# A change to a kernel

A Trainium2 kernel in raw Bass. Each change is traced through the code before it is run; then its result is given, and at the end why.

## The inputs

From the reference program:

~~~python
D_MODEL = 2048
BATCH = 1
SEQ = 256
DEPTH = 1
CHUNK = 64
N_META = 16
Q_BLOCK = 128
N_BRANCH = 2
BRANCH_WIDTH = D_MODEL // 2
HD_A = 128
H_A = BRANCH_WIDTH // HD_A
KV_A = H_A // 2
ROT_A = HD_A // 4
H_IDX = D_MODEL // 128
D_IDX = 64
ROT_IDX = D_IDX // 4
TOPK_MAX = 256
DK_B = 128
H_B = BRANCH_WIDTH // DK_B
DV_B = BRANCH_WIDTH // H_B
ROPE_THETA = 500000.0
EPS = 1e-6
SPLIT_SIZES = (H_A * HD_A, KV_A * HD_A, KV_A * HD_A, BRANCH_WIDTH,
               H_IDX * D_IDX, D_IDX, H_IDX,
               H_B * DK_B, H_B * DK_B, H_B * DV_B, BRANCH_WIDTH,
               N_BRANCH * D_MODEL)
N_IN = sum(SPLIT_SIZES)
GRID_W = 64
CTX_LEN = 256
D_MIX = D_MODEL
HEAD_DIM = 128
NA_WIDTH = D_MIX // 2
NA_HEADS = NA_WIDTH // HEAD_DIM
NA_KH = 8
NA_KW = 16
FN_WIDTH = D_MIX // 4
FN_GROUPS = 4
FN_GROUP_DIM = FN_WIDTH // FN_GROUPS
HY_WIDTH = D_MIX - NA_WIDTH - FN_WIDTH
HY_ORDER = 2
HY_BANDS = 16
HY_EMB = 1 + 2 * HY_BANDS
HY_FILTER_HIDDEN = 64
HY_FAST_DECAY = 0.3
def setup_inputs(seed=0):
    out = dict(first_inputs(seed))
    for name, value in second_inputs(seed + 1).items():
        if name != "x":
            out[name + "_2"] = value
    return out
def setup_inputs(seed=0):
    import zlib
    import numpy as np
    out = dict(_drawn_inputs(seed))
    spreads = {}
    factors = {'hgrn_lb_logits': 8.0,
     'norm_g': 4.465,
     'q_norm_g': 8.0,
     'k_norm_g': 8.0,
     'idx_k_norm_g': 8.0,
     'hgrn_out_norm_g': 21.387,
     'norm1_g_2': 39.354,
     'norm2_g_2': 38.294,
     'na_rpb_2': 200.0,
     'hy_conv_b_2': 200.0,
     'hy_b1_2': 8.0,
     'hy_b2_2': 8.0,
     'hy_freq_2': 8.0,
     'hy_bias_2': 37.088,
     'mix_norm_g_2': 200.0,
     'ffn_conv_b_2': 54.655,
     'final_norm_g_2': 20.584}
    for name, (base, spread) in spreads.items():
        noise = np.random.default_rng([zlib.crc32(name.encode()), seed]).standard_normal(out[name].shape)
        drawn = base * np.exp(spread * noise) if base else spread * noise
        out[name] = jnp.asarray(drawn.astype(out[name].dtype))
    for name, factor in factors.items():
        out[name] = (out[name] * factor).astype(out[name].dtype)
    return out
~~~

## The kernel

This version passes the check below. Parts that the changes do not touch are left out, as marked.

~~~python
import concourse.bass as bass
from concourse import mybir
from contextlib import ExitStack
import numpy as np
D = 2048
KT = D // 128
SEQ = 256
META = 16
T = META + SEQ
TOPK = 64
EPS = 1e-6
NEG = -1e30
# ... lines 13 to 16 left out
RING = 4
MEM = 544
# ... lines 19 to 22 left out
V_QN, V_KN, V_ON, V_LB, V_FCB, V_FCW2 = 240, 241, 242, 243, 259, 303
V_FCW0, V_FCW1, V_IK, V_END = 347, 391, 435, 436
PHASES = [("FB", "Tall", 4), ("QB", "Tx", 4), ("IB", "Tall", 4), ("QI", "Tx", 4), ("K", "K", 1), ("KA", "Tall", 2),
          ("QA", "Tx", 4), ("VA", "Tall", 2), ("ZB", "Tx", 4), ("ZA", "Tx", 4), ("GA", "Tx", 8), ("GB", "Tx", 8),
          ("E", "BR", 8), ("F", "T", 8),
          ("G", "T", 4), ("H", "N2", 4), ("IH", "T", 6), ("IF", "T", 2), ("J", "N2", 4), ("IQ", "T", 8),
          ("OA", "T8", 8), ("OB", "T8", 8),
          ("L", "T", 44), ("M0", "DN", 11), ("M1", "DN", 11)]
U0, NU, UNITS, C0, CHUNK = {}, {}, [], [], []
for _n, _k, _c in PHASES:
    U0[_n] = len(UNITS)
    NU[_n] = _c
    for _i in range(_c):
        C0.append(len(CHUNK))
        CHUNK += [(len(UNITS), _q) for _q in range(2 if _k == "T8" else 4)]
        UNITS.append((_n, _k, _i))
# ... lines 39 to 44 stand in the diff
ADA_PE, ADA_AT, ADA_SLOT, ADA_HALF, ADA_SUM = 32, {}, {}, {}, {}
def ada_tile_at(u, off, sum_at=None):
    n = len(ADA_SLOT)
    pair = CHUNK[C0[u]:C0[u + 1]][-1][1] == 1
    ADA_AT[u + pair, 0 if pair else 1] = n
    ADA_SLOT[n] = C0[u] + off
    if n >= ADA_PE:
        ADA_HALF[C0[u] + off] = n, 0
        ADA_HALF[C0[u] + off + 1] = n, 1
        ADA_SUM[n] = (sum_at, sum_at + 1024) if isinstance(sum_at, int) else sum_at
for _u in range(1, 33):
    ada_tile_at(_u, -1)
for _n in ("GB", "E"):
    for _u in (0, 1, 2, 4, 5, 6):
        ada_tile_at(U0[_n] + _u, -2, 2048)
for _u in range(0, 8, 2):
    ada_tile_at(U0["F"] + _u, -2, 20480)
for _u in range(8):
    ada_tile_at(U0["G"] + _u, -2, 24320)
for _u in range(1, 8):
    ada_tile_at(U0["IH"] + _u, -2, 10240)
ada_tile_at(U0["J"], -2, 4096)
for _u in (2, 3):
    ada_tile_at(U0["J"] + _u, -2, 6144)
for _u in (1, 2, 3):
    ada_tile_at(U0["IQ"] + _u, -2, 8192)
for _u in (4, 5, 6, 7):
    ada_tile_at(U0["IQ"] + _u, -2, (21504, 20480))
for _u in range(0, 14, 2):
    ada_tile_at(U0["OA"] + _u, -2, (21504, 20480))
for _u in range(1, 32, 2):
    ada_tile_at(U0["L"] + _u, -2, 22528)
# ... lines 77 to 85 left out
for _u, (_n, _k, _i) in enumerate(UNITS):
    for _h in range((C0[_u + 1] - C0[_u]) // 2):
# ... lines 88 to 90 left out
        if (_u, _h) in ADA_AT:
            ENTRY["ada", ADA_AT[_u, _h]] = len(RELEASE)
            _n = ADA_AT[_u, _h]
# ... lines 94 to 98 left out
PL_AT, _k = {}, 0
# ... lines 100 to 118 left out
def evacuated(u, p):
    return (u - p) // 2 + 1 if u >= p else 0
def program(nc, A, out):
# ... lines 122 to 126 left out
    with ctx:
        top = [MEM]
        def at(name, shape, offset, dt=F32):
            return nc.alloc_sbuf_tensor_at(name, shape, dt, offset=4 * offset)
        def sb(name, shape, dt=F32):
            t = at(name, shape, top[0], dt)
            top[0] += -(-int(np.prod(shape[1:])) // 8) * 8
            return t
        sems = {}
        def S(name):
            if name not in sems:
                sems[name] = ctx.enter_context(nc.semaphore(name))
            return sems[name]
        raw = [sb(f"raw{i}", [128, RW]) for i in range(RING)]
        whi = [sb(f"whi{i}", [128, CW], F32R) for i in range(4)]
        wlo = [sb(f"wlo{i}", [128, CW], F32R) for i in range(4)]
        phi = sb("phi", [128, KT, T], F32R)
        plo = sb("plo", [128, KT, T], F32R)
        base = top[0]
        arena = sb("arena", [128, 29496])
        r_hi = at("r_hi", [128, KT, T], base + 18576, F32R)
        r_lo = at("r_lo", [128, KT, T], base + 22928, F32R)
        y_hi = at("y_hi", [128, KT, 256], base + 12288, F32R)
        y_lo = at("y_lo", [128, KT, 256], base + 23696, F32R)
        c_hi = at("c_hi", [128, KT, 256], base + 4096, F32R)
        c_lo = at("c_lo", [128, KT, 256], base + 8192, F32R)
        o_hi = at("o_hi", [128, 8, 256], base + 25856, F32R)
# ... lines 154 to 159 stand in the diff
        ptmp = sb("ptmp", [128, 2, T])
        stat = sb("stat", [128, 64])
        small = sb("small", [128, 128])
        modL = sb("modL", [128, 96])
        modC = sb("modC", [128, 32])
        gains = sb("gains", [128, 48])
        cst = sb("cst", [128, 16, 32])
        ones32 = sb("ones32", [128, 32])
        ps = [ctx.enter_context(nc.psum_tensor(f"ps{i}", [128, 512], F32)) for i in range(8)]
        def R(a, *shape):
            n = int(np.prod(shape))
            v = arena[:, a:a + n]
            return v.rearrange("p (a b) -> p a b", a=shape[0]) if len(shape) == 2 else v
        def RA(a, *shape):
            return R(21300 + a, *shape)
        def rx(v, n):
            return v.rearrange("p (a b) -> p a b", a=n)
# ... lines 177 to 179 left out
        q_b, z_b = R(0, 2048), R(0, 2048)
# ... lines 181 to 185 left out
        gates = R(4096, 2, 4096)
# ... lines 187 to 189 left out
        q_i, o_a = R(18576, 2048), R(18576, 2048)
        v_b = R(20624, 3, 1024)
        z_a = R(20624, 2048)
# ... lines 193 to 210 left out
        L, P, PT = R(13920, 2, T), R(14464, 4, T), R(15552, 2, 384)
        sqq = [R(15104, 512), R(15616, 512), R(27824, 512), R(14592, 512)]
        rq, rqs = small[:, 108:124], small[:, 72:88]
        x1T = R(0, KT, 256)
# ... lines 215 to 221 left out
        kcT = R(12288, 8 * 256)
# ... lines 223 to 233 left out
        fT, y2f = R(20480, 1024), R(20480, 2, 512)
# ... lines 235 to 243 left out
        qkT = R(4096, 16 * 256)
# ... lines 245 to 247 left out
        Uraw = R(25856, 48, 64)
        flip, kcol = R(28928, 128), R(29056, 64)
        scr_n = R(4096, 1024)
# ... lines 251 to 257 stand in the diff
        w_br = A["w_branch"].rearrange("l b (kt p) n -> p (l b kt) n", p=128)
        w_o = A["w_out"].rearrange("l (kt p) n -> p (l kt) n", p=128)
        w_ada = A["ada_w_2"].rearrange("l (kt p) n -> p (l kt) n", p=128)
# ... lines 261 to 264 left out
        def chunk_of(c):
            u, q = CHUNK[c]
            w = 576 if UNITS[u][1] == "K" else CW
            e = ENTRY["w", u, q // 2]
            return u, q, w, e, raw[e % RING][:, w * (q % 2):w * (q % 2) + w]
        def slots(first, last=None):
            last = last or first
            return range(START[first], C0[U0[last] + NU[last]])
        def wait_evacs(eng, u):
            for p in range(2):
                eng.wait_ge(S(f"gemm_free{p}"), evacuated(u, p))
# ... lines 276 to 291 left out
        def _(sp):
            sp.dma_start(cols[:, :], A["vecT"]).then_inc(S("vec_in"), 16)
# ... lines 294 to 301 left out
            def load(src, u, c, k0=0):
                for h in range((C0[u + 1] - C0[u]) // 2):
                    e = ENTRY["w", u, h]
                    slot_free(e)
                    dst = rx(raw[e % RING][:, :], 8)
                    if e == 0:
                        for k in (0, 4):
                            sp.dma_start(dst[:, k:k + 4, :], src[:, k:k + 4, c:c + UC]).then_inc(S("loaded0" if k else "first_in"), 16)
                            load_x(3 if k else 2)
                    else:
                        sp.dma_start(dst, src[:, k0 + 8 * h:k0 + 8 * h + 8, c:c + UC]).then_inc(S(f"loaded{e % RING}"), 16)
# ... lines 313 to 371 left out
            for i in range(4):
                load(w_in2, U0["G"] + i, 1024 + UC * i)
                if i == 1:
                    sp.wait_ge(S("pl_lo"), 32)
                    sp.wait_ge(S("ada_sum"), 1)
                    for dst, src in ((w3[0:64, :], A["hy_w3_2"].rearrange("a k n -> (a k) n")), (kF, A["k_F"]), (kG, A["k_G"]),
                                     (win, A["k_win"]), (bias_row[0:1, :], A["hy_bias_2"].rearrange("a b n -> a (b n)"))):
                        sp.dma_start(dst, src).then_inc(S("fil_in"), 16)
# ... lines 380 to 407 left out
            for i in range(44):
                load(w_up, U0["L"] + i, FF * (i % 2) + UC * (i // 2))
                if i == 4:
                    sp.wait_ge(S("mm"), START["L"])
# ... lines 412 to 424 left out
        def _(pool):
# ... lines 426 to 433 left out
        def _(act):
# ... lines 435 to 439 left out
            def chain(ins):
                n_chain[0] += 1
                ins.then_inc(S("act_chain"), 1)
                act.wait_ge(S("act_chain"), n_chain[0])
            def hi(c):
# ... lines 445 to 451 left out
                nc.scalar.activation(whi[c % 4][:, 0:w], src, ACT.Copy).then_inc(S("split_hi"), 1)
            def down_hi(u):
                i = u - U0["M0"]
                if i < 11:
                    wait_evacs(act, U0["L"] + min(4 * i + 3, 43))
                if i >= 2:
                    act.wait_ge(S("mm"), C0[u - 1])
                k = 4 * (u % 2)
                nc.scalar.activation(dhi[:, k:k + 4, :], rx(actT[:, 1024 * (i % 11):1024 * (i % 11) + 1024], 4), ACT.Copy)\
                    .then_inc(S("dn_hi"), 1)
# ... lines 462 to 471 stand in the diff
                for t in range(2):
                    c = nc.scalar.activation(dst[:, t, UC * i:UC * i + UC], ps[2 * p + t][:, 0:UC], ACT.Copy)
                c.then_inc(S(f"gemm_free{p}"), 1)
            def evacuate(u):
                name, _, i = UNITS[u]
                p = u % 2
                if name == "QB":
                    if i == 0:
                        act.wait_ge(S("pl_lo"), 16)
                    ev_T(u, q_b[:, 512 * i:512 * i + 512], 256)
                elif name in ("IB", "VA"):
                    k = 2 * i + (8 if name == "VA" else 0)
                    act.wait_ge(S("mm"), C0[u + 1])
# ... lines 485 to 490 left out
                    c.then_inc(S(f"gemm_free{p}"), 1)
                elif name == "QI":
                    ev_T(u, q_i[:, 512 * i:512 * i + 512], 256)
                elif name == "K":
                    act.wait_ge(S("mm"), C0[u + 1])
                    nc.scalar.activation(kiT[:, :], ps[2 * p][:, 0:T], ACT.Copy)
                    nc.scalar.activation(wiT[0:16, :], ps[2 * p + 1][0:16, 0:256], ACT.Copy).then_inc(S(f"gemm_free{p}"), 1)
                elif name == "KA":
                    ev_T(u, k_a[:, 2 * T * i:2 * T * i + 2 * T], T)
                elif name == "QA":
                    act.wait_ge(S("mm"), C0[u + 1])
# ... lines 502 to 505 left out
                    for h in range(2):
                        nc.scalar.activation(sqq[i][:, 256 * h:256 * h + 256], ps[2 * p + h][:, 0:256], ACT.Square).then_inc(S("x_sq"), 1)
                        c = nc.scalar.activation(q_a[:, 512 * i + 256 * h:512 * i + 256 * h + 256], ps[2 * p + h][:, 0:256], ACT.Copy,
                                                 scale=cols[:, V_QN:V_QN + 1])
                    c.then_inc(S(f"gemm_free{p}"), 1)
# ... lines 511 to 531 left out
                elif name == "IH":
                    if i >= 2:
                        act.wait_ge(S("hy_tp"), 2 * i - 2)
                    act.wait_ge(S("mm"), C0[u + 1])
                    for h in range(2):
                        j = 2 * i + h
                        nc.scalar.activation(cv[:, j % 4, :], ps[2 * p + h][:, 0:256], ACT.Identity,
                                             scale=cols[:, V_HCW + 12 + j:V_HCW + 13 + j], bias=cols[:, V_HCB + j:V_HCB + j + 1])\
                            .then_inc(S("cv_mid"), 1)
                elif name == "IF":
                    if i == 0:
                        act.wait_ge(S("fil"), 4)
                    ev_T(u, fT[:, 512 * i:512 * i + 512], 256)
                elif name == "IQ":
                    if i == 0:
                        act.wait_ge(S("ys"), 4)
                    if i == 1:
# ... lines 549 to 570 stand in the diff
                dst, k = (v_b, n) if n < 8 else (v_a, n - 8)
                act.wait_ge(S("vt_tp"), n + 1)
                nc.scalar.activation(dst[0:META, 0, 128 * k:128 * k + 128], ps[6][0:META, 0:128], ACT.Copy)
                nc.scalar.activation(dst[:, 1:3, 128 * k:128 * k + 128], rx(ps[6][:, 128:384], 2), ACT.Copy).then_inc(S("vt_tok"), 1)
            def slot(c):
                u, q = CHUNK[c]
                name, _, i = UNITS[u]
                if q == 0 and u + 1 < len(UNITS) and UNITS[u + 1][1] == "DN":
                    down_hi(u + 1)
# ... lines 580 to 589 stand in the diff
                        act.wait_ge(S("ada_mm"), CLOSE[k][1] + 1)
                    else:
                        act.wait_ge(S("ada_sum"), k - 1)
                    act.wait_ge(S("ada_tp"), k)
                    nc.scalar.activation(ada_rows[k], ps[7][:, :], ACT.Copy).then_inc(S("ada_copied"), 1)
            def silu(z):
                nc.scalar.activation(z, z, ACT.Silu).then_inc(S("z_silu"), 1)
            def recurrence(s):
# ... lines 598 to 600 left out
                if s == S_SIG:
                    wait_evacs(act, U0["FB"] + 3)
# ... lines 603 to 607 left out
                if s == S_QB:
                    wait_evacs(act, U0["QB"] + 3)
                    nc.scalar.activation(q_b, q_b, ACT.Silu).then_inc(S("hg_q"), 1)
# ... lines 611 to 617 left out
                if s == S_KD + 1:
                    act.wait_ge(S("kd_diff"), 1)
                    nc.scalar.activation(KD, KD, ACT.Exp, scale=-1.0).then_inc(S("kd_exp"), 1)
                h = s - S_KDT
                if 0 <= h < 8:
# ... lines 623 to 626 left out
                    nc.scalar.activation(KDT[:, h % 2, 128:256], ps[4 + h % 2][:, 128:256], ACT.Copy).then_inc(S("kd_t"), 1)
# ... lines 628 to 633 left out
                if 0 <= g < 4:
                    act.wait_ge(S("hg_mean"), g + 1)
                    nc.scalar.activation(ort[:, 512 * g:512 * g + 512], ps[6][:, :], ACT.Sqrt, bias=epsc).then_inc(S("hg_root"), 1)
# ... lines 637 to 641 left out
            def attention(s):
# ... lines 643 to 647 left out
                if 0 <= c < NNORM and not odd:
# ... lines 649 to 652 left out
                    nc.scalar.activation(rt[:, c % 2, 0:w], ps[4][:, 0:w], ACT.Sqrt, bias=epsc).then_inc(S("nk_root"), 1)
# ... lines 654 to 672 left out
                if 0 <= b < 16:
# ... lines 674 to 677 left out
                    nc.scalar.activation(PT[:, b % 2, 128:384], ps[6][:, 128:384], ACT.Copy).then_inc(S("at_pt"), 1)
                if s == S_Y:
                    wait_evacs(act, U0["ZB"] + 3)
                    silu(z_b)
                if s == S_Y + 1:
                    wait_evacs(act, U0["ZA"] + 3)
                    silu(z_a)
                q = s - S_Y - 2
                if 0 <= q < 4:
# ... lines 687 to 690 left out
                    nc.scalar.activation(y_hi[:, k:k + 4, :], rx(y, 4), ACT.Copy).then_inc(S("y_hi_set"), 1)
            def raw_planes(g):
                act.wait_ge(S(f"x_in{g}"), 16)
                for kt in range(4 * g, 4 * g + 4):
                    nc.scalar.activation(r_hi[:, kt, :], xT[:, kt, :], ACT.Copy, scale=cols[:, V_NG + kt:V_NG + kt + 1]).then_inc(S("raw_hi"), 1)
# ... lines 696 to 713 left out
            for i in range(2):
                nc.scalar.activation(cst[:, :, i], cols[:, V_C + 16 * i:V_C + 16 * i + 16], ACT.Silu).then_inc(S("cst_set"), 1)
            for c in slots("FB", "GB"):
                slot(c)
                u, q = CHUNK[c]
                if c == 3:
                    act.wait_ge(S("x_mean"), 1)
                    nc.scalar.activation(root0, ps[4][:, 0:T], ACT.Sqrt, scale=128.0 / D, bias=epsc).then_inc(S("x_root"), 1)
                for kt in PL_AT.get(c - 1, []):
                    act.wait_ge(S("pl_tmp"), kt + 1)
                    nc.scalar.activation(phi[:, kt, :], xT[:, kt, :], ACT.Copy).then_inc(S("pl_hi"), 1)
                if (u, q) in TURN_AT:
                    tokens_of(TURN_AT[u, q])
                if c == S_QN + 1:
                    act.wait_ge(S("x_mean"), 2)
                    nc.scalar.activation(rq, ps[6][:, 0:16], ACT.Sqrt, bias=epsc).then_inc(S("x_root"), 1)
                if u == U0["K"] + 1 and q == 0:
                    act.wait_ge(S("wi_tp"), 1)
                    nc.scalar.activation(wi[:, :, :], rx(ps[6][:, 0:32], 2), ACT.Copy, scale=16 ** -0.5 * 64 ** -0.5).then_inc(S("wi_set"), 1)
                recurrence(c)
                attention(c)
            wait_evacs(act, U0["GB"] + 7)
            def context(s):
                g = s - S_CQ
                if 0 <= g < 4:
                    if g == 0:
                        act.wait_ge(S("x_in0"), 32)
                    if g >= 2:
                        act.wait_ge(S("sq_add"), g - 1)
                    nc.scalar.activation(rx(sq_c[:, min(g, 1), :], 4), ctxT[:, 4 * g:4 * g + 4, :], ACT.Square).then_inc(S("x_sq"), 1)
                if s == S_CQ + 8:
                    act.wait_ge(S("x_mean"), 3)
                    nc.scalar.activation(rootc, ps[4][:, 0:256], ACT.Sqrt, scale=128.0 / D, bias=epsc).then_inc(S("x_root"), 1)
                kt = s - S_CX
                if 0 <= kt < 16:
# ... lines 749 to 751 left out
                    nc.scalar.activation(c_hi[:, kt, :], ctxT[:, kt, :], ACT.Identity, bias=modC[:, kt:kt + 1]).then_inc(S("pl_hi"), 1)
            def squares(s, k, first, sqx, total):
                u, q = CHUNK[s]
                i = u - U0[first] - 1
                if q == 0 and 0 <= i < 8:
                    act.wait_ge(S(f"gemm_free{(u - 1) % 2}"), evacuated(u - 1, (u - 1) % 2))
# ... lines 758 to 760 left out
            def root(k, dst):
                act.wait_ge(S("res_mean"), k + 1)
                nc.scalar.activation(dst, ps[6][:, 0:256], ACT.Sqrt, scale=128.0 / D, bias=epsc).then_inc(S("res_root"), 1)
            def stream_hi(k, kt, shift):
                act.wait_ge(S("res_tmp"), 16 * k + kt + 1)
                nc.scalar.activation(phi[:, kt, 0:256], ptmp[:, kt % 2, 0:256], ACT.Identity, bias=shift).then_inc(S("res_hi"), 1)
            def filters(s):
                for i, (src, dst) in enumerate(((hid0, hid0), (hid, hid))):
                    if s == S_SIN + 2 + 4 * i:
                        act.wait_ge(S("sin_arg"), i + 1)
                        nc.scalar.activation(dst[0:64, :], src[0:64, :], ACT.Sin).then_inc(S("sin"), 1)
                for o in range(2):
                    m = s - S_FIL - 9 * o - 4
                    if 0 <= m < 4:
                        n = 4 * o + m
                        act.wait_ge(S("ks_m"), n + 1)
                        nc.scalar.activation(Ksp[o][:, m, :], ps[4 + m % 2][:, :], ACT.Copy).then_inc(S("ksp"), 1)
                    if m == 4:
                        act.wait_ge(S("ks_mm"), o + 1)
                        act.wait_ge(S("ksp"), 4 * o + 4)
                        nc.scalar.activation(Ksp[o][0:1, 2, :], ps[4][0:1, :], ACT.Copy).then_inc(S("nyq"), 1)
            def tokens_of_hyena(n):
# ... lines 783 to 785 left out
                nc.scalar.activation(u_tok[:, :, 128 * n:128 * n + 128], rx(ps[6][:, 0:256], 2), ACT.Copy).then_inc(S("hy_tok"), 1)
            def row_norm(i, src, n, scr):
# ... lines 788 to 790 left out
                nc.scalar.activation(stat[:, 20 + k:21 + k], stat[:, k:k + 1], ACT.Sqrt, scale=1.0 / n, bias=epsc).then_inc(S("row_root"), 1)
            def mixes(s):
# ... lines 793 to 806 left out
                if 0 <= t < 2:
                    act.wait_ge(S("fl_mm"), t + 1)
                    nc.scalar.activation(y2f[:, t, :], ps[6 + t][:, :], ACT.Copy).then_inc(S("fl_out"), 1)
# ... lines 810 to 817 left out
            def pair_hi(g, kt, dst, bank):
# ... lines 819 to 823 left out
                for j in range(2):
                    nc.scalar.activation(ptmp2[:, 256 * j:256 * j + 256], ps[bank][:, 256 * j:256 * j + 256], ACT.Copy,
                                         scale=cols[:, V_MIX + kt + j:V_MIX + kt + j + 1]).then_inc(S("mix_tmp"), 1)
                act.wait_ge(S("mix_tmp"), 2 * g + 2)
                nc.scalar.activation(dst, rx(ptmp2, 2), ACT.Copy).then_inc(S("mix_hi"), 1)
            def neighbourhood(s):
# ... lines 830 to 838 left out
                if b is not None:
# ... lines 840 to 844 left out
                    nc.scalar.activation(PT2[:, b % 2, :], ps[6][:, :], ACT.Copy).then_inc(S("at_pt"), 1)
# ... lines 846 to 850 left out
                    row_norm(4 + t, y2a[:, t, :], 1024, scr_n)
            for c in slots("E", "OB"):
                slot(c)
                u, q = CHUNK[c]
                i = u - U0["E"]
                if i < 8 and q == 1:
                    g = gates[:, :, 512 * i:512 * i + 512]
                    nc.scalar.activation(g, g, ACT.Sigmoid).then_inc(S("g_sig"), 1)
                if 1 <= i <= 8 and q == 0:
                    act.wait_ge(S("merged"), i)
                    nc.scalar.activation(phi[:, 2 * i - 2:2 * i, 0:256], rx(gates[:, 0, 512 * i - 512:512 * i], 2), ACT.Copy)\
                        .then_inc(S("y_hi_set"), 1)
                context(c)
                squares(c, 0, "F", sqx_f, sum_f)
                if c == START["G"] + 3:
                    root(0, root1)
                if 0 <= c - S_X1 - 1 < 16:
                    kt = c - S_X1 - 1
                    stream_hi(0, kt, modL[:, kt:kt + 1])
# ... lines 870 to 879 left out
            for c in slots("L", "M1"):
                slot(c)
                kt = c - START["L"] - 8
                if 0 <= kt < 16:
                    act.wait_ge(S("x2_tp"), kt + 1)
                    nc.scalar.activation(x2[:, :, 128 * kt:128 * kt + 128], rx(ps[4 + kt % 2][:, 0:256], 2), ACT.Copy).then_inc(S("x2_set"), 1)
# ... lines 886 to 890 left out
            for t in range(2):
# ... lines 892 to 894 left out
                nc.scalar.activation(stat[:, 35 + t:36 + t], stat[:, 15 + t:16 + t], ACT.Sqrt, scale=1.0 / D, bias=epsc).then_inc(S("rms_last"), 1)
        @block.vector
        def _(dve):
# ... lines 898 to 902 left out
            def chain(ins):
                n_chain[0] += 1
                ins.then_inc(S("dve_chain"), 1)
                dve.wait_ge(S("dve_chain"), n_chain[0])
# ... lines 907 to 909 left out
            def lo(c):
# ... lines 911 to 924 left out
            def first_planes(s):
                for kt in PL_AT.get(s - 2, []):
                    dve.wait_ge(S("pl_hi"), kt + 1)
                    v.tensor_tensor(plo[:, kt, :], xT[:, kt, :], phi[:, kt, :].bitcast(F32), ALU.subtract).then_inc(S("pl_lo"), 1)
# ... lines 929 to 932 left out
            def forget(u, i):
# ... lines 934 to 937 left out
                dve.wait_ge(S("mm"), C0[u + 1])
                for h in range(2):
                    m = v.tensor_tensor(f_flat[:, T * (2 * i + h):T * (2 * i + h) + T], ps[2 * p + h][:, 0:T], inv0, ALU.mult)
                m.then_inc(S(f"gemm_free{p}"), 1)
            def ada_half(c):
                if c not in ADA_HALF:
                    return
                n, half = ADA_HALF[c]
# ... lines 946 to 952 left out
                elif n == CLOSE[3][0]:
                    dve.wait_ge(S("mm"), START["F"])
# ... lines 955 to 965 left out
                else:
                    dve.wait_ge(S("ada_acc"), ada_done(n) - 3 + half)
                    t = v.scalar_tensor_tensor(total, x, by, R(ADA_SUM[n - 1][half], 1024), ALU.mult, ALU.add)
                t.then_inc(S("ada_acc"), 1)
            def modulation(k):
# ... lines 971 to 980 left out
                if sec == SC1:
                    v.scalar_tensor_tensor(gains[:, 0:16], modL[:, 16:32], 1.0, cols[:, V_N1:V_N1 + 16], ALU.add, ALU.mult).then_inc(S("gains_set"), 1)
                    v.scalar_tensor_tensor(gains[:, 16:32], modC[:, 16:32], 1.0, cols[:, V_N1:V_N1 + 16], ALU.add, ALU.mult).then_inc(S("gains_set"), 1)
                if sec == SC2:
                    v.scalar_tensor_tensor(gains[:, 32:48], modL[:, 64:80], 1.0, cols[:, V_N2:V_N2 + 16], ALU.add, ALU.mult).then_inc(S("gains_set"), 1)
            def merge(u, i):
                p = u % 2
                dve.wait_ge(S("mm"), C0[u + 1])
                dve.wait_ge(S("g_sig"), i + 1)
                for h in range(2):
                    ga = gates[:, 0, 256 * (2 * i + h):256 * (2 * i + h) + 256]
                    gb = gates[:, 1, 256 * (2 * i + h):256 * (2 * i + h) + 256]
                    v.tensor_tensor(ga, ga, ps[2 * p + h][:, 0:256], ALU.mult)
                    m = v.tensor_tensor(gb, gb, ps[2 * p + h][:, 256:512], ALU.mult)
                m.then_inc(S(f"gemm_free{p}"), 1)
                dve.wait_ge(S(f"gemm_free{p}"), evacuated(u, p))
                v.tensor_tensor(gates[:, 0, 512 * i:512 * i + 512], gates[:, 0, 512 * i:512 * i + 512],
                                gates[:, 1, 512 * i:512 * i + 512], ALU.add).then_inc(S("merged"), 1)
            def resid(u, i):
                p = u % 2
# ... lines 1001 to 1017 stand in the diff
                for h in range(2):
                    j = 2 * i + h
                    dve.wait_ge(S("cv_mid"), j + 1)
                    v.scalar_tensor_tensor(cv[:, j % 4, 1:256], ps[2 * p + h][:, 0:255], cols[:, V_HCW + j:V_HCW + j + 1],
                                           cv[:, j % 4, 1:256], ALU.mult, ALU.add).then_inc(S("cv_left"), 1)
                for h in range(2):
                    j = 2 * i + h
                    dve.wait_ge(S("cv_left"), j + 1)
                    v.scalar_tensor_tensor(cv[:, j % 4, 0:255], ps[2 * p + h][:, 1:256], cols[:, V_HCW + 24 + j:V_HCW + 25 + j],
# ... lines 1027 to 1051 stand in the diff
                if q == 0 and u + 1 < len(UNITS) and UNITS[u + 1][1] == "DN":
                    down_lo(u + 1)
                if c + 4 < CHUNKS:
                    lo(c + 4)
                if c + 1 == C0[u + 1]:
                    if name == "FB":
                        forget(u, i)
                    elif name == "E":
                        merge(u, i)
                    elif name == "F":
                        resid(u, i)
                    elif name in ("OA", "OB"):
# ... lines 1064 to 1071 stand in the diff
            l0, l1 = cols[:, V_LB:V_LB + 8], cols[:, V_LB + 8:V_LB + 16]
            def halves(t, m):
                return t.rearrange("p (n two m) -> p n two m", two=2, m=m)
# ... lines 1075 to 1102 left out
            def recurrence(s):
# ... lines 1104 to 1155 left out
                if s == S_KD + 3:
                    dve.wait_ge(S("b_exp"), 1)
                    v.tensor_tensor(Qt, q_b, dist, ALU.mult).then_inc(S("q_in"), 1)
# ... lines 1159 to 1171 left out
            scale = 128 ** -0.5
            def attention(s):
# ... lines 1174 to 1176 left out
                if 0 <= c < NNORM and not odd:
                    chunk, w, sh, _, gain, _ = rope_of(c)
# ... lines 1179 to 1343 left out
            def spectrum(o, m):
                K = Ksp[o]
# ... lines 1346 to 1427 left out
            for c in slots("E", "OB"):
                slot(c)
                i = CHUNK[c][0] - U0["E"]
                if 1 <= i <= 8 and CHUNK[c][1] == 1:
                    dve.wait_ge(S("y_hi_set"), 4 + i)
                    v.tensor_tensor(plo[:, 2 * i - 2:2 * i, 0:256], rx(gates[:, 0, 512 * i - 512:512 * i], 2),
                                    phi[:, 2 * i - 2:2 * i, 0:256].bitcast(F32), ALU.subtract).then_inc(S("y_lo_set"), 1)
# ... lines 1435 to 1488 left out
                dve.wait_ge(S("rms_last"), t + 1)
                chain(v.reciprocal(stat[:, 55 + t:56 + t], stat[:, 35 + t:36 + t]))
                v.scalar_tensor_tensor(x2[:, t, :], x2[:, t, :], stat[:, 55 + t:56 + t], fgb, ALU.mult, ALU.mult).then_inc(S("final"), 1)
# ... lines 1492 to 1497 stand in the diff
                p = u % 2
                pe.wait_ge(S("split_lo"), c + 1)
                if kind == "DN":
# ... lines 1501 to 1503 left out
                elif q == 0 and u >= 2:
                    pe.wait_ge(S(f"gemm_free{p}"), (u - p) // 2)
                wh, wl = whi[c % 4], wlo[c % 4]
                xh, xl = {"E": (y_hi, y_lo), "G": (c_hi, c_lo), "H": (c_hi, c_lo)}.get(name, (phi, plo))
                if name == "FB":
# ... lines 1509 to 1511 left out
                if kind in ("Tall", "Tx", "T", "T8", "K", "BR"):
                    cc = {"Tall": slice(0, T), "Tx": slice(META, T), "K": slice(0, T)}.get(kind, slice(0, 256))
                    n = 144 if kind == "K" else UC
                    for h in range(2):
                        m = 16 if kind == "K" and h == 1 else 128
                        if kind == "K" and h == 1:
                            cc = slice(META, T)
                        w = cc.stop - cc.start
                        b = 256 * (q // 2) if kind == "BR" else 0
                        o = ps[2 * p + h][0:m, b:b + w]
                        for k4 in range(4):
                            kt = 4 * q + k4
                            k = slice(n * k4 + 128 * h, n * k4 + 128 * h + m)
                            if u == 0 and h == 0:
                                pe.wait_ge(S("raw_lo"), kt + 1)
                            st, en = kt == 0, c + 1 == C0[u + 1] and k4 == 3
# ... lines 1528 to 1536 stand in the diff
                        for nb in range(2):
                            o = ps[(4 if name == "M0" else 0) + 2 * t + nb][:, :]
                            k = slice(512 * nb, 512 * nb + 512)
                            xk = dhi[:, kd, 128 * t:128 * t + 128]
                            yk = dlo[:, kd, 128 * t:128 * t + 128]
                            st, en = i == 0 and q == 0, i == 10 and q == 3
                            mm(o, xk, wh[:, k], start=st, stop=False)
                            mm(o, yk, wh[:, k], start=False, stop=False)
                            l = mm(o, xk, wl[:, k], start=False, stop=en)
# ... lines 1546 to 1591 left out
            def to_tokens(n):
                u = (U0["IB"] if n < 8 else U0["VA"] - 4) + n // 2
                pe.wait_ge(S(f"gemm_free{u % 2}"), evacuated(u, u % 2))
# ... lines 1595 to 1653 left out
            def attention(s):
                c, odd = (s - S_NK) // 2, (s - S_NK) % 2
                if 1 <= c <= 13 and not odd:
                    chunk, w, _, _, _, pm = rope_of(c - 1)
# ... lines 1658 to 1891 left out
            for c in slots("E", "OB"):
                u, q = CHUNK[c]
                name, _, i = UNITS[u]
# ... lines 1895 to 1940 left out
def constants():
    f = np.float32
    K = {"k_id": np.eye(128, dtype=f)}
# ... lines 1944 to 1981 left out
    F = np.concatenate([c, s], 1)
    K["k_F"] = np.ascontiguousarray(F.reshape(2, 128, 512).transpose(1, 0, 2)).astype(f)
    G = 2 * F.T / 512
# ... lines 1985 to 1992 left out
    L = 256
# ... lines 1994 to 2045 left out
~~~

## The check

Each version is built for the chip and then run in the instruction-level simulator with its race detector on. The run must end, and the outputs must be finite and agree with the reference within bounds. A version can fail by a data race, a semaphore race, a deadlock, NaN or inf, wrong values, a read of memory that it has not written, or a refusal by the build. The simulator fills memory that was never written with NaN and refuses most reads of bytes that still belong to an earlier tile.

## Change 1, to the kernel above

~~~diff
--- before.py
+++ after.py
@@ -39,6 +39,11 @@
 CHUNKS = len(CHUNK)
 C0.append(CHUNKS)
 START = {_n: C0[U0[_n]] for _n in U0}
+PAIRED = ("QB", "QI", "ZB", "ZA", "GA", "GB", "F", "G", "IF", "IQ", "OA", "OB", "L")
+LOW_OUT = {}
+for _u, (_n, _k, _i) in enumerate(UNITS):
+    if _n in PAIRED and _n not in ("F", "OA", "OB"):
+        LOW_OUT[_u] = len(LOW_OUT) + 1
 FF = 5632
 SECTIONS = 6
 SH1, SC1, G1, SH2, SC2, G2 = range(SECTIONS)
@@ -154,6 +159,7 @@
         o_lo = [at("o_lo0", [128, 4, 256], base + 27904, F32R), at("o_lo1", [128, 4, 256], base + 17408, F32R)]
         dhi = at("dhi", [128, 8, 256], base + 24576, F32R)
         dlo = at("dlo", [128, 8, 256], base + 26624, F32R)
+        region = at("region", [128, base + 29496 - MEM], MEM, F32R)
         ident = sb("ident", [128, 128])
         mean1 = sb("mean1", [128, 128])
         cols = sb("cols", [128, V_END])
@@ -251,7 +257,7 @@
         x2 = R(16384, 2, D)
         g2b, fgb = R(20480, D), R(22528, D)
         actT = R(4096, 44 * 256)
-        cgt = R(15360, 2, 256)
+        cgt, gsum = R(15360, 2, 256), R(15872, 2, 256)
         t_out, scr_x = R(0, 512), R(1024, 1024)
         ada_rows = [ada_row] * 3 + [R(28296, 512)] * 2 + [R(28672, 512)]
         w_in = A["w_in"].rearrange("l (kt p) n -> p (l kt) n", p=128)
@@ -462,10 +468,11 @@
             epsc = small[:, 0:1]
             def ev_T(u, dst, n):
                 p = u % 2
+                pair = UNITS[u][0] in PAIRED
                 act.wait_ge(S("mm"), C0[u + 1])
                 for h in range(2):
-                    c = nc.scalar.activation(dst[:, n * h:n * h + n], ps[2 * p + h][:, 0:n], ACT.Copy)
-                c.then_inc(S(f"gemm_free{p}"), 1)
+                    c = nc.scalar.activation(dst[:, n * h:n * h + n], ps[2 * p + h][:, 256 * pair:256 * pair + n], ACT.Copy)
+                c.then_inc(S("low_out" if pair else f"gemm_free{p}"), 1)
             def ev_N(u, dst, i):
                 p = u % 2
                 act.wait_ge(S("mm"), C0[u + 1])
@@ -549,22 +556,27 @@
                         act.wait_ge(S("ada_acc"), ada_done(HOP_IQ))
                     k = 2048 * (i % 2) + 512 * (i // 2)
                     ev_T(u, qkT[:, k:k + 512], 256)
+                elif name == "L":
+                    if i % 2:
+                        ev_T(u, actT[:, 256 * (i - 1):256 * (i - 1) + 512], 256)
+                    else:
+                        ev_T(u, gsum[:, :, :].rearrange("p a b -> p (a b)"), 256)
                 elif name == "J":
                     if i == 0:
                         act.wait_ge(S("ada_acc"), ada_done(HOP_J))
                     ev_N(u, v2, i)
-            def glu_mid(u):
-                p = u % 2
+            def glu(c):
+                u, q = CHUNK[c]
                 i = u - U0["L"]
-                if i % 2 == 0:
-                    act.wait_ge(S("mm"), C0[u + 1])
+                if UNITS[u][0] != "L" or i % 2 == 0:
+                    return
+                if q == 1:
+                    wait_evacs(act, u - 1)
                     for h in range(2):
-                        if u - 1 >= U0["L"]:
-                            act.wait_ge(S(f"gemm_free{1 - p}"), evacuated(u - 1, 1 - p))
-                        nc.scalar.activation(cgt[:, h, :], ps[2 * p + h][:, 0:256], ACT.Identity,
-                                             scale=cols[:, V_FCW1 + i + h:V_FCW1 + i + h + 1],
-                                             bias=cols[:, V_FCB + i + h:V_FCB + i + h + 1]).then_inc(S("cv_mid"), 1)
-                else:
+                        nc.scalar.activation(cgt[:, h, :], gsum[:, h, :], ACT.Identity,
+                                             scale=cols[:, V_FCW1 + i - 1 + h:V_FCW1 + i + h],
+                                             bias=cols[:, V_FCB + i - 1 + h:V_FCB + i + h]).then_inc(S("cv_mid"), 1)
+                if q == 3:
                     act.wait_ge(S("cv_all"), 12 + i + 1)
                     nc.scalar.activation(cgt[:, :, :], cgt[:, :, :], ACT.Gelu_apprx_tanh).then_inc(S("gelu"), 1)
             def tokens_of(n):
@@ -580,10 +592,8 @@
                 if c + 4 < CHUNKS:
                     hi(c + 4)
                 if c + 1 == C0[u + 1]:
-                    if name == "L":
-                        glu_mid(u)
-                    else:
-                        evacuate(u)
+                    evacuate(u)
+                glu(c)
                 if c in CLOSE_AT:
                     k = CLOSE_AT[c]
                     if k < 2:
@@ -1001,17 +1011,59 @@
                 dve.wait_ge(S("mm"), C0[u + 1])
                 if i % 4 == 0:
                     dve.wait_ge(S("xt_in"), 16 + 4 * i)
-                for h in range(2):
-                    c = x1T[:, 2 * i + h, :]
-                    m = v.tensor_tensor(c, c, ps[2 * p + h][:, 0:256], ALU.add)
+                for half in range(2):
+                    for h in range(2):
+                        c = x1T[:, 2 * i + h, :]
+                        m = v.tensor_tensor(c, c, ps[2 * p + h][:, 256 * half:256 * half + 256], ALU.add)
+                    if half == 0:
+                        chain(m)
                 m.then_inc(S(f"gemm_free{p}"), 1)
             def resid2(u, i):
                 p = u % 2
                 dve.wait_ge(S("mm"), C0[u + 1])
+                for half in range(2):
+                    for h in range(2):
+                        kt = 2 * i + h
+                        c = x1T[:, kt, :]
+                        m = v.scalar_tensor_tensor(c, ps[2 * p + h][:, 256 * half:256 * half + 256],
+                                                   modL[:, 16 * G1 + kt:16 * G1 + kt + 1], c, ALU.mult, ALU.add)
+                    if half == 0:
+                        chain(m)
+                m.then_inc(S(f"gemm_free{p}"), 1)
+            def add_high(u):
+                name, _, i = UNITS[u]
+                p = u % 2
+                w = 512 * i
+                if name == "QB":
+                    dst = q_b[:, w:w + 512]
+                elif name == "QI":
+                    dst = q_i[:, w:w + 512]
+                elif name == "ZB":
+                    dst = z_b[:, w:w + 512]
+                elif name == "ZA":
+                    dst = z_a[:, w:w + 512]
+                elif name == "GA":
+                    dst = gates[:, 0, w:w + 512]
+                elif name == "GB":
+                    dst = gates[:, 1, w:w + 512]
+                elif name == "G":
+                    dst = kcT[:, w:w + 512]
+                elif name == "IF":
+                    dst = fT[:, w:w + 512]
+                elif name == "IQ":
+                    k = 2048 * (i % 2) + 512 * (i // 2)
+                    dst = qkT[:, k:k + 512]
+                elif i % 2:
+                    dst = actT[:, 256 * (i - 1):256 * (i - 1) + 512]
+                else:
+                    dst = gsum[:, :, :].rearrange("p a b -> p (a b)")
+                dve.wait_ge(S("low_out"), LOW_OUT[u])
                 for h in range(2):
-                    kt = 2 * i + h
-                    c = x1T[:, kt, :]
-                    m = v.scalar_tensor_tensor(c, ps[2 * p + h][:, 0:256], modL[:, 16 * G1 + kt:16 * G1 + kt + 1], c, ALU.mult, ALU.add)
+                    m = v.tensor_tensor(dst[:, 256 * h:256 * h + 256], dst[:, 256 * h:256 * h + 256], ps[2 * p + h][:, 0:256], ALU.add)
+                if name == "L" and i % 2:
+                    chain(m)
+                    dve.wait_ge(S("gelu"), i // 2 + 1)
+                    m = v.tensor_tensor(dst, dst, cgt[:, :, :].rearrange("p a b -> p (a b)"), ALU.mult)
                 m.then_inc(S(f"gemm_free{p}"), 1)
             def convolve(u, i):
                 p = u % 2
@@ -1027,25 +1079,18 @@
                                            cv[:, j % 4, 0:255], ALU.mult, ALU.add).then_inc(S("cv_all"), 1)
                 dve.wait_ge(S("cv_all"), 2 * i + 2)
                 dve.sem_inc(S(f"gemm_free{p}"), 1)
-            def glu(u, i):
-                p = u % 2
-                if i % 2 == 0:
+            def glu(c):
+                u, q = CHUNK[c]
+                i = u - U0["L"]
+                if UNITS[u][0] == "L" and i % 2 == 1 and q == 2:
                     for h in range(2):
-                        dve.wait_ge(S("cv_mid"), 12 + i + (h + 1))
-                        v.scalar_tensor_tensor(cgt[:, h, 1:256], ps[2 * p + h][:, 0:255], cols[:, V_FCW0 + i + h:V_FCW0 + i + h + 1],
+                        dve.wait_ge(S("cv_mid"), 12 + i - 1 + (h + 1))
+                        v.scalar_tensor_tensor(cgt[:, h, 1:256], gsum[:, h, 0:255], cols[:, V_FCW0 + i - 1 + h:V_FCW0 + i + h],
                                                cgt[:, h, 1:256], ALU.mult, ALU.add).then_inc(S("cv_left"), 1)
                     for h in range(2):
-                        dve.wait_ge(S("cv_left"), 12 + i + (h + 1))
-                        v.scalar_tensor_tensor(cgt[:, h, 0:255], ps[2 * p + h][:, 1:256], cols[:, V_FCW2 + i + h:V_FCW2 + i + h + 1],
+                        dve.wait_ge(S("cv_left"), 12 + i - 1 + (h + 1))
+                        v.scalar_tensor_tensor(cgt[:, h, 0:255], gsum[:, h, 1:256], cols[:, V_FCW2 + i - 1 + h:V_FCW2 + i + h],
                                                cgt[:, h, 0:255], ALU.mult, ALU.add).then_inc(S("cv_all"), 1)
-                    dve.wait_ge(S("cv_all"), 12 + i + 2)
-                    dve.sem_inc(S(f"gemm_free{p}"), 1)
-                else:
-                    dve.wait_ge(S("gelu"), i // 2 + 1)
-                    dve.wait_ge(S("mm"), C0[u + 1])
-                    for h in range(2):
-                        m = v.tensor_tensor(actT[:, 256 * (i - 1) + 256 * h:256 * (i - 1) + 256 * h + 256], cgt[:, h, :], ps[2 * p + h][:, 0:256], ALU.mult)
-                    m.then_inc(S(f"gemm_free{p}"), 1)
             def slot(c):
                 u, q = CHUNK[c]
                 name, _, i = UNITS[u]
@@ -1064,8 +1109,9 @@
                         resid2(u, i)
                     elif name == "IH":
                         convolve(u, i)
-                    elif name == "L":
-                        glu(u, i)
+                if q == 0 and u - 1 in LOW_OUT:
+                    add_high(u - 1)
+                glu(c)
                 k = CLOSE_AT.get(c - 2)
                 if k is not None and CLOSE[k][2] != G2:
                     modulation(k)
@@ -1492,6 +1538,15 @@
         @block.tensor
         def _(pe):
             mm = nc.tensor.matmul
+            PHI = base - 2 * KT * T
+            PLANES = {"FB": (base + 18576, base + 22928, T), "E": (base + 12288, base + 23696, 256), "G": (base + 4096, base + 8192, 256)}
+            PLANES["H"] = PLANES["G"]
+            def both(name, kt, first, w):
+                hi, lo, n = PLANES.get(name, (PHI, PHI + KT * T, T))
+                a, b = hi + n * kt + first, lo + n * kt + first
+                if name == "OA":
+                    a, b = base + 25856 + 256 * kt, (base + 27904 if kt < 4 else base + 17408) + 256 * (kt % 4)
+                return bass.AP(region, a - MEM, [[region.shape[1], 128], [b - a, 2], [1, w]])
             def chunk(c):
                 u, q = CHUNK[c]
                 name, kind, i = UNITS[u]
@@ -1528,9 +1583,18 @@
                             if kind == "BR":
                                 st, en = kt % 8 == 0, kt % 8 == 7
                             xk, yk = xh[:, k4 if name == "OA" else kt, cc], xl[:, k4 if name == "OA" else kt, cc]
-                            mm(o, wh[:, k], xk, start=st, stop=False)
-                            mm(o, wh[:, k], yk, start=False, stop=False)
-                            l = mm(o, wl[:, k], xk, start=False, stop=en)
+                            if name in PAIRED:
+                                pair = rx(ps[2 * p + h][:, :], 2)
+                                if not en:
+                                    mm(pair, wh[:, k], both(name, kt, cc.start, w), start=st, stop=False)
+                                    l = mm(o, wl[:, k], xk, start=False, stop=False)
+                                else:
+                                    mm(o, wl[:, k], xk, start=False, stop=False)
+                                    l = mm(pair, wh[:, k], both(name, kt, cc.start, w), start=False, stop=True)
+                            else:
+                                mm(o, wh[:, k], xk, start=st, stop=False)
+                                mm(o, wh[:, k], yk, start=False, stop=False)
+                                l = mm(o, wl[:, k], xk, start=False, stop=en)
                 elif kind == "DN":
                     kd = 4 * p + q
                     for t in range(2):
~~~

### Trace

1. The hunks in order.
- Top: adds `PAIRED` and `LOW_OUT` (unit to running count).
- Memory: `region`, an F32R alias from `MEM` to the arena's end, and `gsum = R(15872, 2, 256)`.
- ACT `ev_T`: for paired units copies PSUM columns 256..511 and increments `low_out`, no longer `gemm_free{p}`.
- ACT `evacuate`: gains an "L" branch. `glu_mid` becomes `glu(c)`, run at q 1 and 3 of odd L units.
- ACT `slot`: always `evacuate(u)`, then `glu(c)`.
- DVE `resid` and `resid2`: add both bank halves with a `chain` between them.
- DVE `add_high`: adds PSUM columns 0..255 to the SBUF copy and increments `gemm_free{p}`.
- DVE `glu(c)`: reads `gsum` at q 2.
- DVE `slot`: calls `add_high(u - 1)` at q 0 of the next unit.
- PE: `both` builds a two-plane moving operand, and paired matmuls write a whole 512-column bank.

2. Does `both` address the right bytes? `phi` and `plo` each take 16*272 = 4352 words, a multiple of 8, and `base` is taken just after them, so `PHI = base - 8704` is `phi` and `PHI + 4352` is `plo`. For QB, kt 3, first = 16: a = PHI + 816 + 16, and b is 4352 further on. For G: a = base+4096+256kt, and b is 4096 further, matching `c_hi` and `c_lo`. For OA, kt 4: a = base+26880, b = base+17408, step -9472, inside the partition row and inside 16 bits. Dim 0 steps `region.shape[1]`, one row of `region`, and the later dims stay within it, as the Trainium skill's SBUF page requires. The planes' offsets hold. `xh` for OA is set in left-out lines.

3. Are the PSUM flags right? The first matmul of a paired unit (kt 0) is the pair with `start=True` over all 512 columns. The `wl` product then accumulates into `o`, columns 0..255. On the last kt the `wl` product goes first and the pair stops the group. The Trainium skill's PSUM page gives the whole bank as the zero region, and the only start there is the first matmul. The result is low = wh*hi + wl*hi, high = wh*lo. Their sum is the old value. 512 fp32 columns are one bank. Closed.

4. Do the two evacuations overlap wrongly? ACT waits `mm >= C0[u + 1]`, copies the high half, and the second copy increments `low_out`. DVE waits `low_out >= LOW_OUT[u]` before reading the bank and `dst`. ACT visits units in index order, and `LOW_OUT` is numbered in the same order, so QB+0 gives 1, QB+3 gives 4, QI+0 gives 5. PE may rewrite the bank only after `gemm_free{p}`, now from DVE. Each VectorE add has one PSUM input. No unordered pair shows here.
`resid`: the first half's second add is chained before the second half rereads `c`; the first add precedes it on VectorE's FIFO queue.

5. The L phase. `gsum` covers 15872..16383, after `cgt` (15360..15871) and before `x2` at 16384. L+0: ACT copies into `gsum` at q 3, and DVE adds at q 0 of L+1. ACT waits `wait_evacs(act, u - 1)` at q 1 and writes `cgt`; DVE works on it at q 2 after `cv_mid >= 12 + 0 + 1` and 14 in all. ACT runs gelu at q 3 after `cv_all >= 14`. DVE multiplies at q 0 of L+2 after `gelu >= 1`, with the add chained first. At L+3 q 1, ACT's `wait_evacs` on L+2 also covers L+1's multiply, which protects `cgt`. Middle (L+21): `cv_mid` waits 33 and 34, while earlier IH and L pairs have given 12 + 20 and this pair adds 2. Last: L+43 is finished by DVE at M0 q 0. `down_hi` of M0+10 asks for L+43 at M0+9, later than that. Closed.

6. Does a wait on `gemm_free` now sit ahead of its own supplier? Formerly ACT's `ev_T` raised `gemm_free` for the paired units that it evacuated, inside the unit's last slot. Now DVE raises it one slot later, in `slot(C0[u + 1])`. Within the FB..GB loop, ACT calls `slot(c)` before `recurrence(c)`, so a wait at the next unit's q 0 comes after `hi(c + 4)` and can be served. The values of `S_QB` and `S_Y` are in left-out lines, so those places stay open.

7. The end of that loop is printed: after `for c in slots("FB", "GB")` ACT executes `wait_evacs(act, U0["GB"] + 7)`. Unit numbers: FB 0-3, QB 4-7, IB 8-11, QI 12-15, K 16, KA 17-18, QA 19-22, VA 23-24, ZB 25-28, ZA 29-32, GA 33-40, GB 41-48, E from 49. So GB+7 is unit 48, p = 0, and the wait needs `gemm_free0 >= 25` and `gemm_free1 >= 24`. Each unit gives one increment, so the 25th of parity 0 belongs to unit 48. Unit 50 cannot supply it, because PE waits `gemm_free0 >= 25` before unit 50.

8. Who gives unit 48's increment? `GB` is in `PAIRED`, so it is `add_high(48)`, called in DVE's `slot(c)` when `q == 0 and u - 1 in LOW_OUT`, i.e. c = C0[49]. All units so far have 4 chunks, so c = 196. In that same DVE slot an earlier statement is `lo(c + 4)`, here `lo(200)`.

9. Can `lo(200)` finish? Its body is left out, but PE waits only `split_lo >= c + 1` before using both `whi` and `wlo`, and `split_hi` is raised by ACT's `hi`. The low part is the remainder after the high part, so `lo(200)` depends on `hi(200)`. ACT issues `hi(200)` in `slot(196)`. Its last slot before the wait is 195, which issued `hi(199)`. `slot(196)` lies in the next ACT loop, `slots("E", "OB")`, behind `wait_evacs(act, U0["GB"] + 7)`.

10. The cycle: ACT waits for `gemm_free0 >= 25`; that is raised by DVE after `lo(200)`; `lo(200)` waits for `split_hi` of chunk 200; ACT issues it only after its wait. No queue can skip its head, since the Trainium skill gives VectorE and ScalarE strict FIFO queues. In the old kernel ACT had raised this count itself in `slot(195)` for unit 48, so its wait passed. If the left-out GB branch were not an `ev_T`, `low_out` would fall short and DVE would stop in `add_high` instead: also a hang.

11. Other moved readers: `merge` reads `gates` after `g_sig`, whose sigmoid is behind ACT's GB+7 wait, so it is ordered but never reached. `squares` waits on F units, which DVE still releases in their own last slot.

12. Ranking: the arithmetic, addresses and PSUM flags close on the printed lines. The cycle at the GB/E boundary stands on every schedule and comes before any output. A race in left-out consumers of `q_b` or `q_i` is only possible. The forecast is a deadlock between ACT and DVE at chunk 196.

Verdict before the run: it deadlocks (chance of passing: 6 in 100).

### Result

The version read memory that it had not written, or went out of bounds.

~~~text
RuntimeError: Attempt to read data for sbuf tensor region_75 (id: 32) accessed memory that's potentially conflicting with
  - phi_61 (line 135, 
~~~

## Trying a fix

The message refuses a read of `region_75` (id 32) because its bytes may conflict with `phi_61`. Line 135 goes with `phi_61`: with the five added lines, it is the `return nc.alloc_sbuf_tensor_at` inside `at`. The text is cut after it. The change's `region` is only read: `both` gives PE an operand in it, first for QB, while ACT and DVE write through `phi` and `plo`. The addresses agree, but the bytes still belong to the writing tensors. A repair must write and read them through one tensor. `c_hi`/`c_lo` in G and `o_hi`/`o_lo` in OA have the same slip, so all become views of `region`. Steps 6 to 10 name a second fault behind this one; `add_high` moves ahead of `lo(c + 4)`, which also serves other ACT waits placed before the next slot.

~~~diff
--- before.py
+++ after.py
@@ -146,7 +146,12 @@
         whi = [sb(f"whi{i}", [128, CW], F32R) for i in range(4)]
         wlo = [sb(f"wlo{i}", [128, CW], F32R) for i in range(4)]
-        phi = sb("phi", [128, KT, T], F32R)
-        plo = sb("plo", [128, KT, T], F32R)
+        top[0] += 2 * KT * T
         base = top[0]
+        region = at("region", [128, base + 29496 - MEM], MEM, F32R)
+        def plane(offset, n, w):
+            a = offset - MEM
+            return region[:, a:a + n * w].rearrange("p (a b) -> p a b", a=n)
+        phi = plane(base - 2 * KT * T, KT, T)
+        plo = plane(base - KT * T, KT, T)
         arena = sb("arena", [128, 29496])
         r_hi = at("r_hi", [128, KT, T], base + 18576, F32R)
@@ -154,11 +159,10 @@
         y_hi = at("y_hi", [128, KT, 256], base + 12288, F32R)
         y_lo = at("y_lo", [128, KT, 256], base + 23696, F32R)
-        c_hi = at("c_hi", [128, KT, 256], base + 4096, F32R)
-        c_lo = at("c_lo", [128, KT, 256], base + 8192, F32R)
-        o_hi = at("o_hi", [128, 8, 256], base + 25856, F32R)
-        o_lo = [at("o_lo0", [128, 4, 256], base + 27904, F32R), at("o_lo1", [128, 4, 256], base + 17408, F32R)]
+        c_hi = plane(base + 4096, KT, 256)
+        c_lo = plane(base + 8192, KT, 256)
+        o_hi = plane(base + 25856, 8, 256)
+        o_lo = [plane(base + 27904, 4, 256), plane(base + 17408, 4, 256)]
         dhi = at("dhi", [128, 8, 256], base + 24576, F32R)
         dlo = at("dlo", [128, 8, 256], base + 26624, F32R)
-        region = at("region", [128, base + 29496 - MEM], MEM, F32R)
         ident = sb("ident", [128, 128])
         mean1 = sb("mean1", [128, 128])
@@ -1095,4 +1099,6 @@
                 u, q = CHUNK[c]
                 name, _, i = UNITS[u]
+                if q == 0 and u - 1 in LOW_OUT:
+                    add_high(u - 1)
                 if q == 0 and u + 1 < len(UNITS) and UNITS[u + 1][1] == "DN":
                     down_lo(u + 1)
@@ -1110,6 +1116,4 @@
                     elif name == "IH":
                         convolve(u, i)
-                if q == 0 and u - 1 in LOW_OUT:
-                    add_high(u - 1)
                 glu(c)
                 k = CLOSE_AT.get(c - 2)
~~~

Every plane that `both` reads is now written through `region`, at unchanged addresses and with no added space. At slot 196 `add_high(48)` needs only the `low_out` count that ACT gave in slot 195, so `gemm_free0` reaches 25 before `lo(200)`. Risks: the OA pair with the negative step, if the ownership check covers its whole span; left-out uses of the planes that want a tensor; and left-out consumers that relied on the earlier release. More likely to pass than not. Chance of passing: 60 in 100.

The patched version was refused by the build.

~~~text
DOES NOT COMPILE: (TensorTensor: I-4283)Source Kernel "kernel:"File "kernel.py",line 942 [INTERNAL_ERROR] [NCC_IBIR228] State buffer allocation failed: total size of tensors that need to be allocated in state buffer to execute I-4283 exceeds state buffer per-partition capacity.
Total accessed bytes per partition: 336328
Tensor details:
arena_62: 117984 Bytes per Partition and total of: 15101952 Bytes in SB
region_61: 218336 Bytes per Partition and total of: 27947008 Bytes in SB
region_61: 218336 Bytes per Partition and total of: 27947008 Bytes in SB
SB partition size: 229376
[cut]
~~~

### A second try, on top of the first

The run says nothing yet on the deadlock; no ownership refusal appeared, but the build stopped before simulation. The first patch fell short in size. The build adds up the whole tensors that one instruction touches. For the TensorTensor at line 942, which likely is the `plo` subtraction with `xT` in the arena, these are `arena_62` with 117984 bytes (29496 words) and `region_61` with 218336 (54584 words), listed twice but counted once: 336328 in total. A partition has 229376. The text is cut later, in the stack. `region` spans from `MEM` to the arena's end, so writing planes through it brings it together with the arena. A repair needs shared tensors no larger than each pair's span: 8704 words for `phi`/`plo`, 8192 for `c_hi`/`c_lo`, 11520 for `o_hi`/`o_lo`; `both` must pick the right one.

~~~diff
--- before.py
+++ after.py
@@ -146,12 +146,10 @@
         whi = [sb(f"whi{i}", [128, CW], F32R) for i in range(4)]
         wlo = [sb(f"wlo{i}", [128, CW], F32R) for i in range(4)]
-        top[0] += 2 * KT * T
+        p_both = sb("p_both", [128, 2 * KT * T], F32R)
         base = top[0]
-        region = at("region", [128, base + 29496 - MEM], MEM, F32R)
-        def plane(offset, n, w):
-            a = offset - MEM
-            return region[:, a:a + n * w].rearrange("p (a b) -> p a b", a=n)
-        phi = plane(base - 2 * KT * T, KT, T)
-        plo = plane(base - KT * T, KT, T)
+        def plane(t, a, n, w):
+            return t[:, a:a + n * w].rearrange("p (a b) -> p a b", a=n)
+        phi = plane(p_both, 0, KT, T)
+        plo = plane(p_both, KT * T, KT, T)
         arena = sb("arena", [128, 29496])
         r_hi = at("r_hi", [128, KT, T], base + 18576, F32R)
@@ -159,8 +157,10 @@
         y_hi = at("y_hi", [128, KT, 256], base + 12288, F32R)
         y_lo = at("y_lo", [128, KT, 256], base + 23696, F32R)
-        c_hi = plane(base + 4096, KT, 256)
-        c_lo = plane(base + 8192, KT, 256)
-        o_hi = plane(base + 25856, 8, 256)
-        o_lo = [plane(base + 27904, 4, 256), plane(base + 17408, 4, 256)]
+        c_both = at("c_both", [128, 8192], base + 4096, F32R)
+        c_hi = plane(c_both, 0, KT, 256)
+        c_lo = plane(c_both, 4096, KT, 256)
+        o_both = at("o_both", [128, 11520], base + 17408, F32R)
+        o_hi = plane(o_both, 8448, 8, 256)
+        o_lo = [plane(o_both, 10496, 4, 256), plane(o_both, 0, 4, 256)]
         dhi = at("dhi", [128, 8, 256], base + 24576, F32R)
         dlo = at("dlo", [128, 8, 256], base + 26624, F32R)
@@ -1551,5 +1551,6 @@
                 if name == "OA":
                     a, b = base + 25856 + 256 * kt, (base + 27904 if kt < 4 else base + 17408) + 256 * (kt % 4)
-                return bass.AP(region, a - MEM, [[region.shape[1], 128], [b - a, 2], [1, w]])
+                t, start = {"G": (c_both, base + 4096), "OA": (o_both, base + 17408)}.get(name, (p_both, PHI))
+                return bass.AP(t, a - start, [[t.shape[1], 128], [b - a, 2], [1, w]])
             def chunk(c):
                 u, q = CHUNK[c]
~~~

The three shared tensors take 34816, 32768 and 46080 bytes, so the arena with any one of them is at most 164064, well under 229376. Addresses stay the same: `o_hi` at 8448 is base + 25856, `o_lo` at 10496 is base + 27904. The simulator has not yet run the moved `add_high`; a wait in a left-out line, a race in a left-out consumer, or the negative step in OA may still fail. Chance of passing: 62 in 100.

The patched version passed the check.

The patched version passed; it was not run on a chip. It gives up no paired matmul: OA's second chunk stays paired through a negative step. Against the refusal, the last patch only changes the tensors through which the same bytes are written and read, so it quiets the check. The two sizes in the build message add up to 336320 bytes; its total of 336328 is 8 more, which the printed text does not explain. No run tested the `add_high` move alone, so the deadlock is not proven. The second cause's "no larger than each pair's span" is too strict: beside the arena's 117984 bytes, 111392 remained, less the instruction's other tensors.

## Why change 1 failed

The rule that decides is in the check's text: most reads of bytes that still belong to an earlier tile, here the tensor through which they were written, are refused, however right the address. Before the change the three matmuls read `xh` and `xl` through the tensors that ACT and DVE had written, so reader and writer agreed.

The first repair met a second rule, which its build message states: the whole size of each distinct tensor that one instruction touches counts against the partition, however few bytes it uses. An alias over most of the buffer cannot stand beside the arena.

The alias removed no semaphore wait, so the refusal is the checker's only. The repair satisfies the ownership rule and moves no bytes.

On a chip. Only the checker objects to this; by the code and the pages no harm to the result on a chip follows (not run).

The trace in hindsight. Step 2 went wrong by omission. It checked where the bytes lie and that the access stays in the row, and concluded "The planes' offsets hold". It assumed that a right address is enough. The declaration of `region` is printed, and the check says that it refuses most reads of bytes that still belong to an earlier tile. Chunk 16 reads `region` long before chunk 196.

Step 12 then ranked the deadlock first, although the alias read comes earlier. The cycle of steps 7 to 10 rests on sound counts (49 units of 4 chunks, `gemm_free0 >= 25`), with GB's use of `ev_T` and the need of `lo(200)` for `hi(200)` inferred from left-out lines. No run showed it: the simulator stopped earlier, and then the build refused. The patched version does not have the cycle, because `add_high(48)` stands before `lo(200)` in DVE's slot 196 while ACT's wait stays between its loops.

To carry over. When a change reads existing buffers through a new overlapping tensor, check under which tensor the bytes were written, as well as the address arithmetic, and rank a refusal at the first such read ahead of any later hang. Keep a shared tensor small enough that it fits in the partition together with the other tensors of each instruction that touches it: the build counts each one's whole size.
